# Scheduling the second-half activation transposes into the weight-preparation steps of the first FFN blocks

A Trainium2 kernel in Tile, reviewed for correctness before it was run.

## The reference

~~~python
import math
import jax, jax.numpy as jnp
from jax import lax
import numpy as np
D_MODEL = 1024
BATCH = 1
SEQ = 1024
DEPTH = 1
DEC_BATCH = 8
DEC_SEQ = 4
PAST_LEN = 8192
PAGE_SIZE = 128
H_A = 4
DK_A = 128
DV_A = 128
QK_A = H_A * DK_A
VW_A = H_A * DV_A
QKV_W = 2 * QK_A + VW_A
CONV_A = 4
CHUNK_A = 64
H_B = 4
E_B = 128
DV_B = 128
HE_B = H_B * E_B
VW_B = H_B * DV_B
CHUNK_B = 32
D_FF = 2816
CONV_F = 3
EPS = 1e-6
IN_SPLITS = (QK_A, QK_A, VW_A, H_A, H_A, VW_A, HE_B, HE_B, VW_B, VW_B, D_MODEL, D_MODEL)
N_IN = sum(IN_SPLITS)
kernel_name = "gdn_hgrn2_convffn_hybrid_step"
def _rmsnorm(x, g):
    xf = x.astype(jnp.float32)
    y = xf * lax.rsqrt(jnp.mean(xf * xf, axis=-1, keepdims=True) + EPS) * g.astype(jnp.float32)
    return y.astype(x.dtype)
def _head_rmsnorm(o, g):
    return o * lax.rsqrt(jnp.mean(o * o, axis=-1, keepdims=True) + EPS) * g.astype(jnp.float32)
def _l2norm(x):
    return x * lax.rsqrt(jnp.sum(x * x, axis=-1, keepdims=True) + EPS)
def _causal_conv(x, buf, w):
    width = w.shape[0]
    L = x.shape[1]
    xp = jnp.concatenate([buf.astype(x.dtype), x], axis=1)
    y = xp[:, 0:L] * w[0]
    for j in range(1, width):
        y = y + xp[:, j:j + L] * w[j]
    return y, xp[:, xp.shape[1] - (width - 1):]
def _to_chunks(t, C):
    B, L, H, D = t.shape
    return t.reshape(B, L // C, C, H, D).transpose(1, 0, 3, 2, 4)
def _from_chunks(t):
    n, B, H, C, D = t.shape
    return t.transpose(1, 0, 3, 2, 4).reshape(B, n * C, H, D)
def _gated_delta(q, k, v, beta, g, S0):
    L = q.shape[1]
    C = math.gcd(L, CHUNK_A)
    q, k, v = _to_chunks(q, C), _to_chunks(k, C), _to_chunks(v, C)
    beta = _to_chunks(beta[..., None], C)[..., 0]
    G = jnp.cumsum(_to_chunks(g[..., None], C)[..., 0], axis=-1)
    idx = jnp.arange(C)
    causal = idx[:, None] >= idx[None, :]
    strict = idx[:, None] > idx[None, :]
    decay = jnp.exp(jnp.where(causal, G[..., :, None] - G[..., None, :], -jnp.inf))
    kb = k * beta[..., None]
    lmat = jnp.where(strict, jnp.einsum('nbhid,nbhjd->nbhij', kb, k) * decay, 0.0)
    eye = jnp.eye(C, dtype=q.dtype)
    a_mat = eye + lmat
    T = lax.linalg.triangular_solve(a_mat, jnp.broadcast_to(eye, a_mat.shape), left_side=True, lower=True)
    value = jnp.einsum('nbhij,nbhje->nbhie', T, v * beta[..., None])
    kcd = jnp.einsum('nbhij,nbhjd->nbhid', T, kb * jnp.exp(G)[..., None])
    attn = jnp.einsum('nbhid,nbhjd->nbhij', q, k) * decay
    G_last = G[..., -1]
    qg = q * jnp.exp(G)[..., None]
    kg = k * jnp.exp(G_last[..., None] - G)[..., None]
    def step(S, xs):
        value_n, kcd_n, attn_n, qg_n, kg_n, gl_n = xs
        u = value_n - jnp.einsum('bhcd,bhde->bhce', kcd_n, S)
        o = jnp.einsum('bhcd,bhde->bhce', qg_n, S) + jnp.einsum('bhij,bhje->bhie', attn_n, u)
        S = S * jnp.exp(gl_n)[..., None, None] + jnp.einsum('bhcd,bhce->bhde', kg_n, u)
        return S, o
    S, o = lax.scan(step, S0, (value, kcd, attn, qg, kg, G_last))
    return _from_chunks(o), S
def _hgrn2(q, k, v, logf, S0):
    L = q.shape[1]
    C = math.gcd(L, CHUNK_B)
    q, k, v = _to_chunks(q, C), _to_chunks(k, C), _to_chunks(v, C)
    Bc = jnp.cumsum(_to_chunks(logf, C), axis=-2)
    Bl = Bc[..., -1, :]
    qg = q * jnp.exp(Bc)
    kg = k * jnp.exp(Bl[..., None, :] - Bc)
    idx = jnp.arange(C)
    causal = (idx[:, None] >= idx[None, :])[:, :, None]
    def step(S, xs):
        q_n, k_n, v_n, b_n, qg_n, kg_n, bl_n = xs
        dec = jnp.exp(jnp.where(causal, b_n[..., :, None, :] - b_n[..., None, :, :], -jnp.inf))
        attn = jnp.einsum('bhie,bhje,bhije->bhij', q_n, k_n, dec)
        o = jnp.einsum('bhce,bhev->bhcv', qg_n, S) + jnp.einsum('bhij,bhjv->bhiv', attn, v_n)
        S = S * jnp.exp(bl_n)[..., None] + jnp.einsum('bhce,bhcv->bhev', kg_n, v_n)
        return S, o
    S, o = lax.scan(step, S0, (q, k, v, Bc, qg, kg, Bl))
    return _from_chunks(o), S
def _layer(x, conv_buf, s_delta, s_hgrn, ffn_buf, lb, g_attn, w_in, w_conv_a, a_log, dt_bias,
           g_out_a, w_branch_a, g_out_b, w_branch_b, w_out, g_ffn, w_ffn_gate, w_ffn_up,
           w_ffn_conv, w_ffn_down):
    f32 = jnp.float32
    dt = x.dtype
    B, L, _ = x.shape
    h = _rmsnorm(x, g_attn)
    z = h @ w_in
    offs = np.cumsum(IN_SPLITS)[:-1].tolist()
    qa, ka, va, aa, ba, oga, qb, fb, ib, ogb, gate_a, gate_b = jnp.split(z, offs, axis=-1)
    qkv, new_conv = _causal_conv(jnp.concatenate([qa, ka, va], axis=-1), conv_buf, w_conv_a)
    qkv = jax.nn.silu(qkv.astype(f32))
    q = qkv[..., :QK_A].reshape(B, L, H_A, DK_A)
    k = qkv[..., QK_A:2 * QK_A].reshape(B, L, H_A, DK_A)
    v = qkv[..., 2 * QK_A:].reshape(B, L, H_A, DV_A)
    q = _l2norm(q) * (DK_A ** -0.5)
    k = _l2norm(k)
    beta = jax.nn.sigmoid(ba.astype(f32))
    g = -jnp.exp(a_log.astype(f32)) * jax.nn.softplus(aa.astype(f32) + dt_bias.astype(f32))
    o_a, s_delta_new = _gated_delta(q, k, v, beta, g, s_delta.astype(f32))
    o_a = _head_rmsnorm(o_a, g_out_a) * jax.nn.silu(oga.astype(f32).reshape(B, L, H_A, DV_A))
    y_a = o_a.reshape(B, L, VW_A).astype(dt) @ w_branch_a
    qh = jax.nn.silu(qb.astype(f32)).reshape(B, L, H_B, E_B)
    f = lb + (1.0 - lb) * jax.nn.sigmoid(fb.astype(f32).reshape(B, L, H_B, E_B))
    o_b, s_hgrn_new = _hgrn2(qh, 1.0 - f, ib.astype(f32).reshape(B, L, H_B, DV_B), jnp.log(f), s_hgrn.astype(f32))
    o_b = _head_rmsnorm(o_b, g_out_b) * jax.nn.silu(ogb.astype(f32).reshape(B, L, H_B, DV_B))
    y_b = o_b.reshape(B, L, VW_B).astype(dt) @ w_branch_b
    mix = jax.nn.sigmoid(gate_a) * y_a + jax.nn.sigmoid(gate_b) * y_b
    x = x + (mix @ w_out).astype(dt)
    h2 = _rmsnorm(x, g_ffn)
    gc, new_ffn = _causal_conv(h2 @ w_ffn_gate, ffn_buf, w_ffn_conv)
    x = x + ((jax.nn.silu(gc) * (h2 @ w_ffn_up)) @ w_ffn_down).astype(dt)
    return x, new_conv, s_delta_new, s_hgrn_new, new_ffn
def setup_inputs(seed: int = 0) -> dict:
    key = jax.random.key(seed)
    ks = jax.random.split(key, 24)
    f32 = jnp.float32
    def nrm(k, shape, scale):
        return jax.random.normal(k, shape, f32) * scale
    dt_init = jnp.exp(jax.random.uniform(ks[10], (DEPTH, H_A), f32, math.log(1e-3), math.log(1e-1)))
    return {
        "x_prompt": nrm(ks[0], (BATCH, SEQ, D_MODEL), 1.0),
        "x_sample": nrm(ks[1], (DEC_BATCH, DEC_SEQ, D_MODEL), 1.0),
        "cache_conv_qkv": nrm(ks[2], (DEPTH, DEC_BATCH, CONV_A - 1, QKV_W), 1.0),
        "state_delta": nrm(ks[3], (DEPTH, DEC_BATCH, H_A, DK_A, DV_A), 0.05),
        "state_hgrn": nrm(ks[4], (DEPTH, DEC_BATCH, H_B, E_B, DV_B), 0.1),
        "cache_ffn_conv": nrm(ks[5], (DEPTH, DEC_BATCH, CONV_F - 1, D_FF), 1.0),
        "g_attn": 1.0 + nrm(ks[6], (DEPTH, D_MODEL), 0.02),
        "w_in": nrm(ks[7], (DEPTH, D_MODEL, N_IN), D_MODEL ** -0.5),
        "w_conv_a": nrm(ks[8], (DEPTH, CONV_A, QKV_W), CONV_A ** -0.5),
        "a_log": jnp.log(jax.random.uniform(ks[9], (DEPTH, H_A), f32, 1.0, 16.0)),
        "dt_bias": dt_init + jnp.log(-jnp.expm1(-dt_init)),
        "g_out_a": 1.0 + nrm(ks[11], (DEPTH, DV_A), 0.02),
        "w_branch_a": nrm(ks[12], (DEPTH, VW_A, D_MODEL), VW_A ** -0.5),
        "lb_logits": nrm(ks[13], (DEPTH + 1, HE_B), 0.5),
        "g_out_b": 1.0 + nrm(ks[14], (DEPTH, DV_B), 0.02),
        "w_branch_b": nrm(ks[15], (DEPTH, VW_B, D_MODEL), VW_B ** -0.5),
        "w_out": nrm(ks[16], (DEPTH, D_MODEL, D_MODEL), D_MODEL ** -0.5),
        "g_ffn": 1.0 + nrm(ks[17], (DEPTH, D_MODEL), 0.02),
        "w_ffn_gate": nrm(ks[18], (DEPTH, D_MODEL, D_FF), D_MODEL ** -0.5),
        "w_ffn_up": nrm(ks[19], (DEPTH, D_MODEL, D_FF), D_MODEL ** -0.5),
        "w_ffn_conv": nrm(ks[20], (DEPTH, CONV_F, D_FF), CONV_F ** -0.5),
        "w_ffn_down": nrm(ks[21], (DEPTH, D_FF, D_MODEL), D_FF ** -0.5),
        "g_final": 1.0 + nrm(ks[22], (D_MODEL,), 0.02),
    }
def reference(x_prompt, x_sample, cache_conv_qkv, state_delta, state_hgrn, cache_ffn_conv,
              g_attn, w_in, w_conv_a, a_log, dt_bias, g_out_a, w_branch_a, lb_logits,
              g_out_b, w_branch_b, w_out, g_ffn, w_ffn_gate, w_ffn_up, w_ffn_conv,
              w_ffn_down, g_final):
    f32 = jnp.float32
    lb_all = jnp.cumsum(jax.nn.softmax(lb_logits.astype(f32), axis=0), axis=0)
    xp, xs = x_prompt, x_sample
    Bp = x_prompt.shape[0]
    p_conv, p_delta, p_hgrn, p_ffn = [], [], [], []
    s_conv, s_delta, s_hgrn, s_ffn = [], [], [], []
    for l in range(DEPTH):
        lb = lb_all[l].reshape(H_B, E_B)
        lw = (g_attn[l], w_in[l], w_conv_a[l], a_log[l], dt_bias[l], g_out_a[l], w_branch_a[l],
              g_out_b[l], w_branch_b[l], w_out[l], g_ffn[l], w_ffn_gate[l], w_ffn_up[l],
              w_ffn_conv[l], w_ffn_down[l])
        xp, c1, d1, h1, f1 = _layer(
            xp, jnp.zeros((Bp, CONV_A - 1, QKV_W), xp.dtype), jnp.zeros((Bp, H_A, DK_A, DV_A), f32),
            jnp.zeros((Bp, H_B, E_B, DV_B), f32), jnp.zeros((Bp, CONV_F - 1, D_FF), xp.dtype), lb, *lw)
        xs, c2, d2, h2, f2 = _layer(
            xs, cache_conv_qkv[l], state_delta[l], state_hgrn[l], cache_ffn_conv[l], lb, *lw)
        p_conv.append(c1); p_delta.append(d1); p_hgrn.append(h1); p_ffn.append(f1)
        s_conv.append(c2); s_delta.append(d2); s_hgrn.append(h2); s_ffn.append(f2)
    y_prompt = _rmsnorm(xp, g_final)
    y_sample = _rmsnorm(xs, g_final)
    return (y_prompt, y_sample,
            jnp.stack(p_conv), jnp.stack(p_delta), jnp.stack(p_hgrn), jnp.stack(p_ffn),
            jnp.stack(s_conv), jnp.stack(s_delta), jnp.stack(s_hgrn), jnp.stack(s_ffn))
_drawn_inputs = setup_inputs
def setup_inputs(seed=0):
    import zlib
    import numpy as np
    out = dict(_drawn_inputs(seed))
    spreads = {}
    factors = {'g_out_a': 7.301, 'g_out_b': 8.0, 'g_ffn': 2.76, 'g_final': 2.816}
    for name, (base, spread) in spreads.items():
        noise = np.random.default_rng([zlib.crc32(name.encode()), seed]).standard_normal(out[name].shape)
        drawn = base * np.exp(spread * noise) if base else spread * noise
        out[name] = __import__('jax').numpy.asarray(drawn.astype(out[name].dtype))
    for name, factor in factors.items():
        out[name] = (out[name] * factor).astype(out[name].dtype)
    return out
~~~

## The kernel before

This version read memory that it had not written, or went out of bounds:

~~~text
RuntimeError: Attempt to read data for sbuf tensor hT_9116 (id: 594) accessed memory that's potentially conflicting with
  - olo_8010 (line 57, id: 543)
~~~

Parts that the change does not touch are left out, as marked.

~~~python
from contextlib import ExitStack
import concourse.bass as bass
import concourse.tile as tile
from concourse import mybir
from concourse.masks import make_identity
from concourse._compat import with_exitstack
F32 = mybir.dt.float32
F32R = mybir.dt.float32r
BF16 = mybir.dt.bfloat16
U32 = mybir.dt.uint32
U8 = mybir.dt.uint8
AF = mybir.ActivationFunctionType
ALU = mybir.AluOpType
P = 128
D = 1024
KD = D // P
SEQ = 1024
NBAT = 8
STEP = 4
T = SEQ + NBAT * STEP
NT = 9
NC = 8
BW = 352
NB = 3
NG = 4
GW = 256
H = 4
FF = 2816
NFF = FF // P
EPS = 1e-6
OFF_Q, OFF_K, OFF_V, OFF_AB, OFF_OGA = 0, 512, 1024, 1536, 1544
QT = [(0, 256), (256, 512), (512, 784), (784, T)]
MID = 512
QW = 272
OFF_QB, OFF_FB, OFF_IB, OFF_OGB, OFF_GA, OFF_GB = 2056, 2568, 3080, 3592, 4104, 5128
# ... lines 36 to 38 left out
def hybrid_step(ctx: ExitStack, tc: tile.TileContext, ins, outs):
    nc = tc.nc
    I = ins
    y_p, y_s, cq_p, dl_p, hg_p, fc_p, cq_s, dl_s, hg_s, fc_s = outs
    PSUM = bass.MemoryType.PSUM
    DRAM = bass.MemoryType.DRAM
    const = ctx.enter_context(tc.tile_pool(name="const", bufs=1))
    hbuf = ctx.enter_context(tc.tile_pool(name="hbuf", bufs=1))
    wpool = ctx.enter_context(tc.tile_pool(name="wpool", bufs=2))
    gp = ctx.enter_context(tc.tile_pool(name="gp", bufs=2))
    psd = ctx.enter_context(tc.tile_pool(name="psd", bufs=4, space=PSUM))
    psm = ctx.enter_context(tc.tile_pool(name="psm", bufs=4, space=PSUM))
    dram = ctx.enter_context(tc.tile_pool(name="dram", bufs=1, space=DRAM))
    def PSD(name="pd"):
        return psd.tile([P, 512], F32, name=name, tag="pd")
    def PSM(name="pm"):
        return psm.tile([P, 512], F32, name=name, tag="pm")
    def hslot(i, shape, dt, name):
        return hbuf.tile(shape, dt, name=name, tag=f"h{i}")
    ident = const.tile([P, P], F32, name="ident")
    make_identity(nc, ident)
    pexp = const.tile([P, 2, 9], F32, name="pexp")
# ... lines 61 to 70 left out
    def w8(name):
        return wpool.tile([P, KD, 256], F32R, name=name, tag="w8", bufs=5)
    def wraw():
        return wpool.tile([P, KD, P], F32, name="wraw", bufs=4)
# ... lines 75 to 96 left out
    NS = NBAT * STEP
# ... lines 98 to 139 left out
    def norm(t, xt, g_bc, work, xn, sq=None):
        n = rows(t)
        ss = work.tile([P, 1], F32, name="ss", bufs=4)
        rs = work.tile([P, 1], F32, name="rs", bufs=4)
# ... lines 144 to 160 left out
    qkv_d = dram.tile([3, H, P, SEQ], F32, name="qkv_d")
    qf_d = dram.tile([2, H, P, SEQ], F32, name="qf_d")
    vb_d = dram.tile([SEQ, H * P], F32, name="vb_d")
    og_d = [dram.tile([H, P, SEQ], F32, name=f"og_d{x}") for x in range(2)]
    oT_d = [dram.tile([H, P, T], F32, name=f"oT_d{x}") for x in range(2)]
    sg_d = [dram.tile([KD, P, T], F32, name=f"sg_d{x}") for x in range(2)]
    dU = dram.tile([NG, 32, 32, 32], F32, name="dU")
    dX = dram.tile([NG, 32, 32, 32], F32, name="dX")
    def conv_proj(W, j, width, wT, cacheT, out_cache, dst, dst_s, zp, src=None):
# ... lines 170 to 172 left out
        z = zp.tile([P, zw], F32, name="z", tag="z")
# ... lines 174 to 188 left out
        co = zp.tile([P, cw], F32, name="co", tag="z")
# ... lines 190 to 196 left out
    def store_conv_cache(src, ntile, r, dst_p, dst_s, pool, tag):
        npad = dst_p.shape[0]
        for k0 in range(0, ntile, 4):
# ... lines 200 to 204 left out
            rowt = pool.tile([r, 4 * P], F32, name="rowt", tag=tag)
# ... lines 206 to 209 left out
    mixc = mixc_x.enter_context(tc.tile_pool(name="mixc", bufs=1))
    cwT = mixc.tile([P, 12, 28], F32, name="cwT")
    fwT = const.tile([P, NFF, 19], F32, name="fwT")
    lbT = const.tile([P, H, 2], F32, name="lbT")
    cout = mixc.tile([P, 12, 27], F32, name="cout")
    qkv_s = mixc.tile([P, 3, H, 32], F32, name="qkv_s")
    done = set()
    def qkv_work(W, j, kind, h, zp=None):
        ti = (4, 0, 8)[kind] + h
        t = gp.tile([P, T], F32, name="sl")
# ... lines 220 to 224 left out
    ini = start.enter_context(tc.tile_pool(name="init", bufs=1))
    n1 = start.enter_context(tc.tile_pool(name="n1", bufs=3))
    g_bc = ini.tile([P, D], F32, name="g_bc")
    wab = ini.tile([P, KD, 16], F32R, name="wab")
    rab = ini.tile([P, KD, 8], F32, name="rab")
    xts = {}
    def load_x(t):
        xts[t] = n1.tile([P, D], F32, name="xt", bufs=6)
        nc.sync.dma_start(out=xts[t][:rows(t)], in_=x_rows(t))
    def norm1(t):
        xn = n1.tile([P, D], F32, name="xn", bufs=3)
# ... lines 236 to 251 left out
    abT = ini.tile([16, T], F32, name="abT")
# ... lines 253 to 269 left out
    cw = ini.tile([28, 1536], F32, name="cw")
# ... lines 271 to 292 left out
    fw = ini.tile([19, FF], F32, name="fw")
    nc.sync.dma_start(out=fw[0:16, :], in_=I["cache_ffn_conv"].rearrange("l b t c -> (l b t) c"))
    nc.sync.dma_start(out=fw[16:19, :], in_=I["w_ffn_conv"].rearrange("l t c -> (l t) c"))
    lr = ini.tile([2, 512], F32, name="lr")
    nc.sync.dma_start(out=lr, in_=I["lb_logits"])
    ga_c = const.tile([P, 2], F32, name="ga_c")
    nc.sync.dma_start(out=ga_c[:, 0:1], in_=I["g_out_a"].rearrange("l (p o) -> p (l o)", o=1))
    nc.sync.dma_start(out=ga_c[:, 1:2], in_=I["g_out_b"].rearrange("l (p o) -> p (l o)", o=1))
    ald = const.tile([P, 2, H], F32, name="ald")
# ... lines 302 to 315 left out
    ab = mixc.tile([P, NT, 8], F32, name="ab")
# ... lines 317 to 327 left out
    ones = mixc.tile([P, P], F32, name="ones")
    nc.gpsimd.memset(ones, 1.0)
    eem = mixc.tile([P, 2, P], F32, name="eem")
# ... lines 331 to 334 left out
    slow = mixc.tile([P, P], F32, name="slow")
    nc.gpsimd.affine_select(out=slow, in_=ones, pattern=[[-1, P]], compare_op=ALU.is_ge, fill=0.0,
                            base=-1, channel_multiplier=1)
    NBLK = P // STEP
    bm = mixc.tile([P, NBLK, STEP], F32, name="bm")
# ... lines 340 to 344 left out
    m96 = mixc.tile([96, NBAT], F32, name="m96")
    for i in range(3):
        nc.gpsimd.tensor_copy(m96[32 * i:32 * i + 32, :], bm[32 * i:32 * i + 32, NBAT * i:NBAT * (i + 1), 0])
    eem_s = mixc.tile([P, 2, P], F32, name="eem_s")
    for k in range(2):
        nc.gpsimd.tensor_tensor(eem_s[:, k, :], eem[:, k, :], bmf, ALU.mult)
    slow_s = mixc.tile([P, P], F32, name="slow_s")
    nc.gpsimd.tensor_tensor(slow_s, slow, bmf, ALU.mult)
    last_s = mixc.tile([P, NBLK, STEP], F32, name="last_s")
    nc.gpsimd.memset(last_s, 0.0)
    nc.gpsimd.tensor_copy(last_s[:, :, STEP - 1], bm[:, :, STEP - 1])
    lmask_u = mixc.tile([P, 5, 64], U8, name="lmask_u")
    with tc.tile_pool(name="lm", bufs=1) as lmp:
        lmask = lmp.tile([P, 5, 64], F32, name="lmask")
# ... lines 359 to 369 left out
    nea = mixc.tile([P, H], F32, name="nea")
    nc.scalar.activation(nea, ald[:, 0, :], AF.Exp)
    nc.vector.tensor_scalar(nea, nea, -1.0, None, op0=ALU.mult)
    lb = mixc.tile([P, 2, H], F32, name="lb")
    lmx = mixc.tile([P, H], F32, name="lmx")
    le = mixc.tile([P, H, 2], F32, name="le")
# ... lines 376 to 382 left out
    gcol = mixc.tile([P, NT, H], F32, name="gcol")
    beta = mixc.tile([P, NT, H], F32, name="beta")
    eG = mixc.tile([P, NC, H], F32, name="eG")
    neG = mixc.tile([P, NC, H], F32, name="neG")
    eGl = mixc.tile([P, NC, H], F32, name="eGl")
    eGl_s = mixc.tile([P, H, NBAT], F32, name="eGl_s")
    gb_s = mixc.tile([P, 2], F32, name="gb_s")
    eG_s = mixc.tile([P, 2], F32, name="eG_s")
    def decay_beta():
        nc.scalar.activation(beta, ab[:, :, 4:8], AF.Sigmoid)
        uy = mp.tile([P, 4, NT, H], F32, name="uy", tag="z")
# ... lines 394 to 413 left out
        gm = mixc.tile([P, NBLK], F32, name="gm")
# ... lines 415 to 429 left out
    mp = mixp.enter_context(tc.tile_pool(name="mix", bufs=2))
    qf_s = mp.tile([P, 2, H, 32], F32, name="qf_s", bufs=1)
    og_s = mp.tile([P, 2, H, 32], F32, name="og_s", bufs=1)
    vb_s = mp.tile([P, P], F32, name="vb_s", bufs=1)
    junk = mp.tile([P, P], BF16, name="junk", bufs=1)
    def os_tile(shape, name):
        return mp.tile(shape, F32, name=name, tag="os", bufs=4)
# ... lines 437 to 441 left out
    def act_work(W, j, func, dst, dst_s, key, post=None):
        t = gp.tile([P, T], F32, name="sl")
# ... lines 444 to 463 left out
    def gate_work(W, j, x, d):
        t = gp.tile([P, T], F32, name="sg", tag="sl")
        yield from proj_cm(W, j, P, lambda nb, ps: nc.scalar.activation(t[:, nb * BW:(nb + 1) * BW], ps, AF.Sigmoid))
        nc.scalar.dma_start(out=sg_d[x][d], in_=t)
    def ib_work():
        for q in range(2):
            hi, lo = w_in_pair(OFF_IB + q * 256, OFF_IB + q * 256 + P)
            for t in range(NT):
                n = rows(t)
                if t == NC - 1:
                    hs = mp.tile([P, KD, 2 * NS], F32R, name="hs", tag="um", bufs=1)
# ... lines 475 to 477 left out
                if t < NC:
                    mm3(ps[:n, :256], hhi[:, :, t * P:t * P + n], hlo[:, :, t * P:t * P + n], hi, lo,
                        [(k, k) for k in range(KD)])
                    if t % 4 == 0:
                        vt = gp.tile([P, T], F32, name="vt", tag="sl")
# ... lines 483 to 487 left out
                else:
                    mm_s(ps[:, :256], hs, hi, lo, [(k, k) for k in range(KD)])
                    vt = gp.tile([P, T], F32, name="vts", tag="sl")
# ... lines 491 to 498 left out
    def pair(c0, c1, f0, f1):
        W = w_in_pair(c0, c1)
# ... lines 501 to 526 left out
    def sample_load(src, h, g):
        Sb = mp.tile([P, 4, P], F32, name="Sb")
        nc.sync.dma_start(out=Sb, in_=src[0, 4 * g:4 * g + 4, h].rearrange("b d e -> d b e"))
        return Sb
    def sample_products(src, cols, nk):
        ps = PSM()
        pv = ps[:, :nk * P].rearrange("p (a h b t) -> p a h b t", a=nk, h=H, t=STEP)
        for h in range(H):
            for g in range(2):
                Sb = sample_load(src, h, g)
                for b in range(4):
                    ts = slice(STEP * (4 * g + b), STEP * (4 * g + b + 1))
                    nc.tensor.matmul(pv[:, :, h, 4 * g + b, :], Sb[:, b, :], cols[:, :, h, ts], start=True, stop=True)
                yield 0.2
        sT = mp.tile([P, 2, P], F32, name="sT", bufs=1)
# ... lines 542 to 546 left out
    def sample_update(src, dst, keys, u, scale):
        ks = mp.tile([P, 2, P], F32R, name="ksp", tag="sT", bufs=1)
        ks = [ks[:, 0, :], ks[:, 1, :]]
        us = [mp.tile([P, P], F32R, name="usp", tag=tag, bufs=1) for tag in ("t1_s", "U2_s")]
# ... lines 551 to 553 left out
        for h in range(H):
            hs = slice(32 * h, 32 * h + 32)
            st = mp.tile([P, 2, P], F32R, name="st", tag="UA_s", bufs=1)
# ... lines 557 to 560 left out
            for g in range(2):
                Sb = sample_load(src, h, g)
                gs = slice(4 * g, 4 * g + 4)
                um = mp.tile([P, 4, P], F32R, name="um", bufs=1)
# ... lines 565 to 575 left out
    def gdn_group(g, St):
        gs = slice(g * GW, (g + 1) * GW)
        c0 = 2 * g
        x3 = mp.tile([P, 2, H, GW], F32, name="x3", tag="x3", bufs=1)
# ... lines 580 to 587 left out
        kvt = mp.tile([P, 8, 2, P], F32, name="kvt", bufs=1)
        UA = mp.tile([P, 8, 2, P], F32, name="UA", bufs=1)
        sst = mp.tile([P, 2, 8], F32, name="sst")
# ... lines 591 to 598 left out
        pr = mp.tile([P, 8], F32, name="pr")
        sk = mp.tile([P, 8], F32, name="sk")
        eq = mp.tile([P, 8], F32, name="eq")
        kgs = mp.tile([P, 8], F32, name="kgs")
# ... lines 603 to 607 left out
        for p0 in range(0, 8, 4):
            EE = os_tile([P, 4, P], "EE")
            ps = PSM()
            for p in range(p0, p0 + 4):
                cc, h = pairs[p]
                A = mp.tile([P, P], F32, name="A")
# ... lines 614 to 632 left out
        X = os_tile([P, 8, 32], "X")
# ... lines 634 to 651 left out
        Xd = mp.tile([P, 8, 32], F32, name="Xd", bufs=1)
        Yd = mp.tile([P, 8, 32], F32, name="Yd", bufs=1)
        XW = mp.tile([P, 8, 64], F32, name="XW", bufs=1)
        W5 = mp.tile([P, 8, 32], F32, name="W5", bufs=1)
# ... lines 656 to 700 left out
        oss = mp.tile([P, 8], F32, name="pss")
        for cc in range(2):
# ... lines 703 to 707 left out
            else:
# ... lines 709 to 713 left out
                yv = mp.tile([P, H, P], F32, name="yv", bufs=1)
                t1 = mp.tile([P, H, P], F32, name="t1", bufs=1)
# ... lines 716 to 722 left out
            ut = mp.tile([P, H, P], F32, name="ut", bufs=1)
# ... lines 724 to 729 left out
            Sn = mp.tile([P, H, P], F32, name="St")
# ... lines 731 to 743 left out
        og = mp.tile([P, H, GW], F32, name="og", tag="z")
# ... lines 745 to 750 left out
    def gdn_sample():
        def T1(name, w=P):
            return mp.tile([P, w], F32, name=name, bufs=1)
        kvt = mp.tile([P, 2, P], F32, name="kvt_s", bufs=1)
# ... lines 755 to 769 left out
        A = T1("A_s")
# ... lines 771 to 773 left out
        EE = mp.tile([P, 2, P], F32, name="EE_s", tag="sT", bufs=1)
# ... lines 775 to 780 left out
        UA = mp.tile([P, 2, P], F32, name="UA_s", bufs=1)
# ... lines 782 to 804 left out
        yv, t1, ut = mp.tile([P, P], F32, name="yv_s", tag="U2_s", bufs=1), T1("t1_s"), T1("ut_s")
# ... lines 806 to 813 left out
        o_sb = mp.tile([P, 1, P], F32, name="o_s", tag="A_s", bufs=1)
        nc.vector.tensor_tensor(o_sb[:, 0, :], po[:, 0:P], t1, ALU.add)
        oss = mp.tile([P, 8], F32, name="pss_s", bufs=1)
# ... lines 817 to 885 left out
    def hgrn_group(g, St, attn):
        gs = slice(g * GW, (g + 1) * GW)
        need(("vb", 0), ("vb", 1), *[("qf", k, h) for k in range(2) for h in range(H)])
        qf = mp.tile([P, 2, H, GW], F32, name="qf", tag="x3", bufs=1)
        for kind in range(2):
            nc.sync.dma_start(out=qf[:, kind], in_=qf_d[kind, :, :, gs].rearrange("h p t -> p h t"))
        vB = mp.tile([P, 2, H, P], F32, name="vB", tag="UA", bufs=1)
# ... lines 893 to 905 left out
        oss = mp.tile([P, 8], F32, name="pss")
        for cc in range(2):
# ... lines 908 to 917 left out
            Sn = mp.tile([P, H, P], F32, name="St")
# ... lines 919 to 928 left out
        og = mp.tile([P, H, GW], F32, name="og", tag="z")
# ... lines 930 to 935 left out
    def hgrn_sample():
        need(("vb", 0), ("vb", 1), *[("qf", k, h) for k in range(2) for h in range(H)])
        def T1(name, tag, w=P):
            return mp.tile([P, w], F32, name=name, tag=tag, bufs=1)
# ... lines 940 to 955 left out
        o_sb = mp.tile([P, 1, P], F32, name="o_s", tag="A_s", bufs=1)
        nc.vector.tensor_tensor(o_sb[:, 0, :], po[:, 0:P], t1, ALU.add)
        oss = mp.tile([P, 8], F32, name="pss_s", bufs=1)
# ... lines 959 to 1004 left out
    attn = mp.tile([P, 8, P], F32, name="attn", tag="kvt", bufs=1)
# ... lines 1006 to 1013 left out
    x1_d = dram.tile([T, D], F32, name="x1_d")
    act_d = dram.tile([NFF, P, T], F32, name="act_d")
    post = ctx.enter_context(tc.tile_pool(name="post", bufs=1))
    mA = post.tile([P, 2, KD, 2 * QW], F32R, name="mA", tag="mA")
    x1s = post.tile([32, D], F32, name="x1s")
    nc.sync.dma_start(out=x1s, in_=x_rows(NC))
    raw = post.tile([P, 2 * H, T], F32, name="raw", tag="mB")
# ... lines 1021 to 1034 left out
    mB = post.tile([P, 2, KD, 2 * QW], F32R, name="mB", tag="mB")
# ... lines 1036 to 1040 left out
    rp = rpx.enter_context(tc.tile_pool(name="res", bufs=3))
    with tc.tile_pool(name="br", bufs=1) as bp:
        for d0 in range(0, KD, 2):
            hi, lo = load_w([[(H, wba[:, d * P:(d + 1) * P]), (H, wbb[:, d * P:(d + 1) * P])] for d in (d0, d0 + 1)])
            ds = slice(d0, d0 + 2)
            for b0, b1 in QT:
                bs = slice(b0, b1)
                n = b1 - b0
                sga = gp.tile([P, T], F32, name="sga", tag="sl")
                sgb = bp.tile([P, 2, QW], F32, name="sgb")
# ... lines 1051 to 1062 left out
    HK = KD // 2
    def wino_weights(w, f0):
# ... lines 1065 to 1073 left out
        def pair_tile(name):
            t = gp.tile([P, T], F32, name=name, tag="sl")
# ... lines 1076 to 1091 left out
    WOF = ((0, 0), (1, 0), (1, HK), (2, 0), (0, HK), (2, HK), (3, 0))
    def wino(W, X, n, gt, steps, c11, c12, c21, c22):
# ... lines 1094 to 1103 left out
        def tmp(name):
            return gt.tile([P, QW], F32, name=name)[:, :n]
# ... lines 1106 to 1127 left out
        next(steps, None)
    F0 = hslot(0, [P, KD * T], F32, "F0")
    x1 = F0[:, :NC * D].rearrange("p (t d) -> p t d", d=D)
    hT = hslot(1, [P, KD * T], F32, "hT")
    hA = hT[:, :KD * MID].rearrange("p (k t) -> p k t", k=KD)
    hB = hT[:, KD * MID:].rearrange("p (k t) -> p k t", k=KD)
    def x1t(t):
        return x1[:, t, :] if t < NC else x1s
    msp = rpx.enter_context(tc.tile_pool(name="msp", bufs=1))
    g2 = msp.tile([P, D], F32, name="g2")
    nc.scalar.dma_start(out=g2, in_=I["g_ffn"].broadcast_to([P, D]))
    ms = msp.tile([P, KD, 2 * NS], F32R, name="ms")
    nc.scalar.copy(out=ms[:, :, 0:NS], in_=mB[:, 0, :, MID:].bitcast(F32))
    nc.scalar.copy(out=ms[:, :, NS:], in_=mB[:, 1, :, MID:].bitcast(F32))
    w_out = I["w_out"].rearrange("l k n -> (l k) n")
    xr = I["x_prompt"].rearrange("b (t p) d -> p (b t) d", p=P)
    wg = I["w_ffn_gate"].rearrange("l k n -> (l k) n")
    wu = I["w_ffn_up"].rearrange("l k n -> (l k) n")
    wd = I["w_ffn_down"].rearrange("l k n -> (l k) n")
    def norm2(t):
        n = rows(t)
        sq = gp.tile([P, T], F32, name="sq", tag="sl")[:, :D]
        xt = x1t(t)
        nc.scalar.dma_start(out=x1_d[t * P:t * P + n, :], in_=xt[:n])
        norm(t, xt, g2, const, xt, sq)
    def to_raw(t):
        n = rows(t)
        dst, c0 = (hA, t * P) if t * P < MID else (hB, t * P - MID)
        for g in range(2):
            ps = PSM()
            pv = ps.rearrange("p (k n) -> p k n", k=4)
            for k in range(4):
                nc.tensor.transpose(out=pv[:, k, :n], in_=x1t(t)[:n, (4 * g + k) * P:(4 * g + k + 1) * P],
                                    identity=ident[:n, :n])
            nc.scalar.copy(out=dst[:, 4 * g:4 * g + 4, c0:c0 + n], in_=pv[:, :, :n])
    def wino_acts(src, n, tb, ops):
        b11, b12, b21, b22 = (src[:, k:k + HK, c:c + n] for k in (0, HK) for c in (0, n))
        t1, t2, t4 = (tb[:, i * HK * n:(i + 1) * HK * n].rearrange("p (k t) -> p k t", t=n) for i in range(3))
        split(*ops[0], b11)
        nc.vector.tensor_tensor(t1, b12, b11, ALU.subtract)
        nc.vector.tensor_tensor(t2, b22, t1, ALU.subtract)
        yield
        split(*ops[1], t2)
        nc.gpsimd.tensor_tensor(b12, b22, b12, ALU.subtract)
        yield
        split(*ops[2], t1)
        nc.gpsimd.tensor_tensor(t4, b21, t2, ALU.subtract)
        yield
        split(*ops[3], b12)
        yield
        split(*ops[4], b21)
        yield
        split(*ops[5], b22)
        yield
        split(*ops[6], t4)
        yield
    def first_weights():
        g = wino_weights(wg, 0)
        return next(g), g
    for q in range(4):
        hi, lo = load_w([[(KD, w_out[:, c:c + P])] for c in (q * 256, q * 256 + P)])
        qs = slice(q * 256, (q + 1) * 256)
        if q == 3:
            Wn, gen_n = first_weights()
        for t in range(NT):
            n = rows(t)
            if t % 2 == 0 and t < NC:
                res = rp.tile([P, 2, 256], F32, name="res")
                nc.sync.dma_start(out=res, in_=xr[:, t:t + 2, qs])
            ps = PSD()
            if t < NC:
                ks = slice(0, KD)
                mm3(ps[:, :256], mcols(0, ks, t * P, t * P + n), mcols(1, ks, t * P, t * P + n), hi, lo,
                    [(k, k) for k in range(KD)])
                nc.vector.tensor_tensor(x1[:, t, qs], res[:, t % 2], ps[:, :256], ALU.add)
            else:
                mm_s(ps[:, :256], ms, hi, lo, [(k, k) for k in range(KD)])
                for r in range(2):
                    nc.vector.tensor_tensor(x1s[:, qs], x1s[:, qs], ps[r * NS:(r + 1) * NS, :256], ALU.add)
            if q == 3:
                norm2(t)
                if 3 <= t < 7:
                    to_raw(t - 3)
                if t in (4, 5):
                    next(gen_n)
                if t == 6:
                    o1 = post.tile([P, 2, KD, 2 * QW], F32R, name="o1", tag="mA")
                    o1 = o1.rearrange("p a k t -> p (a k t)").rearrange("p (i s k t) -> p i s k t", i=4, s=2, k=HK)
                    opsA = [(o1[:, i, 0, :, :256], o1[:, i, 1, :, :256]) for i in range(4)]
                    opsA += [None] * 3
                    genA = wino_acts(hA, 256, hT[:, KD * MID:], opsA)
                    for _ in range(2):
                        next(genA)
    for _ in range(2):
        next(genA)
    o2 = post.tile([P, 2, KD, 2 * QW], F32R, name="o2", tag="mB")
    o2 = o2.rearrange("p a k t -> p (a k t)").rearrange("p (i s k t) -> p i s k t", i=4, s=2, k=HK)
    for i in range(3):
        opsA[4 + i] = (o2[:, i, 0, :, :256], o2[:, i, 1, :, :256])
    opsB = [((o1 if i < 4 else o2)[:, i % 4, 0, :, :], (o1 if i < 4 else o2)[:, i % 4, 1, :, :]) for i in range(7)]
    rpx.close()
    fpx = ExitStack()
    fp = fpx.enter_context(tc.tile_pool(name="ff", bufs=1, reuse_waits="tile"))
    gt = fpx.enter_context(tc.tile_pool(name="gt", bufs=2, reuse_waits="tile"))
    fout = fp.tile([P, NFF, 18], F32, name="fout")
    zc = fp.tile([P, NFF, 2], F32, name="zc")
    ZW = 2 + MID + NBAT * 6
    NCH = NFF // 2
    def room(o, n):
        return F0[:, o:o + n]
    zb = [room(i * 2 * ZW, 2 * ZW).rearrange("p (f t) -> p f t", f=2) for i in range(2)]
    co = room(4 * ZW, 2 * ZW).rearrange("p (f t) -> p f t", f=2)
    gab = [room(6 * ZW + i * 4 * QW, 2 * 2 * QW).rearrange("p (f t) -> p f t", f=2) for i in range(2)]
    HB = 2 * 2 * QW
    gab = [room(6 * ZW + i * HB, HB).rearrange("p (f t) -> p f t", f=2) for i in range(2)]
    ab_ = [room(6 * ZW + (2 + i) * HB, HB).rearrange("p (f t) -> p f t", f=2) for i in range(2)]
    def gate(f0, half, X, W, steps, ga, z):
        n = (256, QW)[half]
        w = 2 * n
        ns = 0 if half == 0 else NS
        np_ = n - ns
        zs = z[:, :, 2 + MID:].rearrange("p f (b t) -> p f b t", t=6)
        if half == 0:
            nc.gpsimd.memset(z[:, :, 0:2], 0.0)
        else:
            nc.gpsimd.tensor_copy(z[:, :, 0:2], zc[:, f0:f0 + 2, :])
            for f in range(2):
                nc.gpsimd.tensor_copy(zs[:, f, :, 0:2], fwT[:, f0 + f, 0:16].rearrange("p (b t) -> p b t", t=2))
        def q2(f, op):
            op(z[:, f, 2 + n:2 + n + np_], slice(0, np_), None)
            if ns:
                op(zs[:, f, :, 2:], slice(np_, n), STEP)
        def cut(a, c, t):
            a = a[:, c]
            return a if t is None else a.rearrange("p (b t) -> p b t", t=t)
        wino(W, X, n, gt, steps,
             lambda x: nc.scalar.copy(out=z[:, 0, 2:2 + n], in_=x),
             lambda u, x: q2(0, lambda o, c, t: nc.vector.tensor_tensor(o, cut(u, c, t), cut(x, c, t), ALU.add)),
             lambda u, x: nc.vector.tensor_tensor(z[:, 1, 2:2 + n], u, x, ALU.add),
             lambda u, m: q2(1, lambda o, c, t: nc.gpsimd.tensor_tensor(o, cut(u, c, t), cut(m, c, t), ALU.add)))
        if half == 0:
            nc.gpsimd.tensor_copy(zc[:, f0:f0 + 2, :], z[:, :, MID:MID + 2])
        else:
            nc.gpsimd.tensor_copy(fout[:, f0:f0 + 2, 0:2], z[:, :, MID:MID + 2])
            for f in range(2):
                nc.gpsimd.tensor_copy(fout[:, f0 + f, 2:].rearrange("p (b t) -> p b t", t=2), zs[:, f, :, STEP:])
        cw = MID if half == 0 else ZW - 2
        for f in range(2):
            wT = fwT[:, f0 + f, 16:19]
            nc.scalar.activation(co[:, f, :cw], z[:, f, 0:cw], AF.Copy, scale=wT[:, 0:1])
            for q in (1, 2):
                nc.vector.scalar_tensor_tensor(co[:, f, :cw], z[:, f, q:q + cw], wT[:, q:q + 1], co[:, f, :cw],
                                               ALU.mult, ALU.add)
        nc.scalar.activation(ga[:, :, :MID], co[:, :, :MID], AF.Silu)
        if ns:
            for f in range(2):
                cs = co[:, f, MID:cw].rearrange("p (b t) -> p b t", t=6)[:, :, 2:]
                nc.scalar.activation(ga[:, f, MID:].rearrange("p (b t) -> p b t", t=STEP), cs, AF.Silu)
    def up(f0, half, X, W, steps, ga, a):
        n = (256, QW)[half]
        w = 2 * n
        t0 = half * MID
        wino(W, X, n, gt, steps,
             lambda x: nc.vector.tensor_tensor(a[:, 0, :n], x, ga[:, 0, :n], ALU.mult),
             lambda u, x: nc.vector.tensor_tensor(a[:, 0, n:w], u, x, ALU.add),
             lambda u, x: nc.vector.tensor_tensor(a[:, 1, :n], u, x, ALU.add),
             lambda u, m: nc.gpsimd.tensor_tensor(a[:, 1, n:w], u, m, ALU.add))
        nc.vector.tensor_tensor(a[:, 0, n:w], a[:, 0, n:w], ga[:, 0, n:w], ALU.mult)
        nc.vector.tensor_tensor(a[:, 1, :w], a[:, 1, :w], ga[:, 1, :w], ALU.mult)
        nc.scalar.dma_start(out=act_d[f0:f0 + 2, :, t0:t0 + w].rearrange("f p t -> p f t"), in_=a[:, :, :w])
    todo = [(half, f0, k) for half in range(2) for f0 in range(0, NFF, 2) for k in range(2)]
    for _ in gen_n:
        pass
    queue = []
    def fetch(i):
        if i < len(todo):
            g = wino_weights((wg, wu)[todo[i][2]], todo[i][1])
            queue.append((next(g), g))
    fetch(1)
    W = Wn
    late = []
    for i, (half, f0, k) in enumerate(todo):
        fetch(i + 2)
        Wnext, gn = queue.pop(0) if queue else (None, iter(()))
        if i == 0:
            def mixed(gn):
                for _ in range(2):
                    next(genA)
                next(gn)
                yield
                next(genA)
                next(gn)
                yield
                next(gn)
                yield
                next(gn)
                yield
            gn = mixed(gn)
        elif i == 1:
            def mixed1(gn):
                for t in (4, 5, 6, 7, 8):
                    to_raw(t)
                    if t < 8:
                        next(gn)
                        yield
            gn = mixed1(gn)
        elif half == 0 and i == NCH * 2 - 1:
            genB = wino_acts(hB, QW, hT[:, :KD * MID], opsB)
            def mixedB(gn):
                next(gn)
                yield
                next(genB)
                next(genB)
                next(gn)
                yield
                next(genB)
                next(gn)
                yield
                next(genB)
                next(gn)
                yield
            gn = mixedB(gn)
        X = opsA if half == 0 else opsB
        n2 = (i // 2) % 2
        if k == 0:
            gate(f0, half, X, W, gn, gab[n2], zb[n2])
        else:
            up(f0, half, X, W, gn, gab[n2], ab_[n2])
        if half == 0 and i == NCH * 2 - 1:
            for _ in genB:
                pass
        W = Wnext
    store_conv_cache(fout, NFF, 18, fc_p[0, 0], fc_s.rearrange("l b t c -> (l b t) c"), gt, "rowt")
    fpx.close()
    fp = ctx.enter_context(tc.tile_pool(name="ffd", bufs=2, reuse_waits="tile"))
    acc = hslot(0, [P, KD * T], F32, "acc")
    x1 = acc[:, :NC * D].rearrange("p (t d) -> p t d", d=D)
    act = hslot(1, [P, 8 * T], F32R, "act")
    ahi = act[:, :4 * (T + NS)].rearrange("p (k t) -> p k t", k=4)
    alo = act[:, 4 * (T + NS):].rearrange("p (k t) -> p k t", k=4)
    fin = {}
    def load_down(f0):
        hi = w8("whi")
        lo = w8("wlo")
        hv = hi.rearrange("p a b -> p (a b)").rearrange("p (k n) -> p k n", n=D)
        lv = lo.rearrange("p a b -> p (a b)").rearrange("p (k n) -> p k n", n=D)
        for k in range(2):
            rv = wraw().rearrange("p a b -> p (a b)")
            nc.sync.dma_start(out=rv, in_=wd[(f0 + k) * P:(f0 + k + 1) * P, :])
            split(hv[:, k, :], lv[:, k, :], rv)
        return hv, lv
    def load_act(ch):
        s0 = 2 * (ch % 2)
        r = fp.tile([P, 2, T], F32, name="ra")
        nc.sync.dma_start(out=r, in_=act_d[2 * ch:2 * ch + 2].rearrange("f p t -> p f t"))
        nc.scalar.copy(out=ahi[:, s0:s0 + 2, :T], in_=r)
        hv = ahi[:, s0:s0 + 2].bitcast(F32)
        nc.vector.tensor_tensor(alo[:, s0:s0 + 2, :SEQ], r[:, :, :SEQ], hv[:, :, :SEQ], ALU.subtract)
        nc.vector.tensor_tensor(ahi[:, s0:s0 + 2, T:], r[:, :, SEQ:], hv[:, :, SEQ:T], ALU.subtract)
    def down(ch, dh, dl):
        s0 = 2 * (ch % 2)
        for t in [NC] + list(range(NC)):
            n = rows(t)
            ts = slice(t * P, t * P + n)
            for q in range(2):
                qs = slice(q * 512, (q + 1) * 512)
                ps = PSD()
                if t < NC:
                    mm3(ps, ahi[:, s0:s0 + 2, ts], alo[:, s0:s0 + 2, ts], dh[:, :, qs], dl[:, :, qs], [(0, 0), (1, 1)])
                    if ch:
                        nc.vector.tensor_tensor(x1[:, t, qs], x1[:, t, qs], ps, ALU.add)
                    else:
                        nc.scalar.copy(out=x1[:, t, qs], in_=ps)
                else:
                    mm_s(ps, ahi[:, s0:s0 + 2, SEQ:], dh[:, :, qs], dl[:, :, qs], [(0, 0), (1, 1)])
                    for r in range(2):
                        nc.vector.tensor_tensor(x1s[:, qs], x1s[:, qs], ps[r * NS:(r + 1) * NS], ALU.add)
            if 1 <= ch <= 4 and t < NC and t // 2 == ch - 1:
                nc.gpsimd.tensor_tensor(x1[:, t, :], x1[:, t, :], x1r[:, t, :D], ALU.add)
            if ch == NCH - 1:
                yt = fin["y"][:, t, :D] if t < NC else gp.tile([P, T], F32, name="yts", tag="sl")[:, :D]
                norm(t, x1t2(t), fin["g"], const, yt, fin["sq"][:, t % 4, :D])
                dst = y_p.rearrange("b s d -> (b s) d")[t * P:(t + 1) * P, :] if t < NC else \
                    y_s.rearrange("b s d -> (b s) d")
                nc.sync.dma_start(out=dst, in_=yt[:n])
    def x1t2(t):
        return x1[:, t, :] if t < NC else x1s
    nc.sync.dma_start(out=x1s, in_=x1_d[SEQ:, :])
    x1r = post.tile([P, KD, 2 * 2 * QW], F32, name="x1r", tag="mA")
    nc.sync.dma_start(out=x1r[:, :, :D], in_=x1_d[:SEQ, :].rearrange("(t p) d -> p t d", p=P))
    fin["sq"] = post.tile([P, KD, 2 * 2 * QW], F32, name="sq", tag="mB")
    fin["g"] = fin["sq"][:, 4, :D]
    nc.scalar.dma_start(out=fin["g"], in_=I["g_final"].rearrange("(o d) -> o d", o=1).broadcast_to([P, D]))
    Wd = load_down(0)
    load_act(0)
    for ch in range(NCH):
        if ch + 1 < NCH:
            Wn = load_down(2 * ch + 2)
            load_act(ch + 1)
        else:
            fin["y"] = post.tile([P, KD, 2 * 2 * QW], F32, name="y", tag="mA")
        down(ch, *Wd)
        Wd = Wn
_INS = ["x_prompt", "x_sample", "cache_conv_qkv", "state_delta", "state_hgrn", "cache_ffn_conv", "g_attn", "w_in",
        "w_conv_a", "a_log", "dt_bias", "g_out_a", "w_branch_a", "lb_logits", "g_out_b", "w_branch_b", "w_out",
        "g_ffn", "w_ffn_gate", "w_ffn_up", "w_ffn_conv", "w_ffn_down", "g_final"]
_OUTS = [(1, 1024, 1024), (8, 4, 1024), (1, 1, 3, 1536), (1, 1, 4, 128, 128), (1, 1, 4, 128, 128), (1, 1, 2, 2816),
         (1, 8, 3, 1536), (1, 8, 4, 128, 128), (1, 8, 4, 128, 128), (1, 8, 2, 2816)]
def kernel(**inputs):
    import numpy as np
    import concourse.bacc as bacc
    from concourse.bass_utils import run_bass_kernel_spmd
    nc = bacc.Bacc("TRN2", target_bir_lowering=False, num_devices=1, dynamic_dma_scratch_size=512)
    arrays, ins, outs = {}, {}, []
    for name in _INS:
        a = np.ascontiguousarray(inputs[name])
        arrays[f"in_{name}"] = a
        ins[name] = nc.dram_tensor(f"in_{name}", a.shape, mybir.dt.from_np(a.dtype), kind="ExternalInput").ap()
    for i, shape in enumerate(_OUTS):
        outs.append(nc.dram_tensor(f"out_{i}", shape, F32, kind="ExternalOutput").ap())
    with tile.TileContext(nc) as tc:
        hybrid_step(tc, ins, outs)
    r = run_bass_kernel_spmd(nc, [arrays], core_ids=[0])
    return tuple(r.results[0][f"out_{i}"] for i in range(len(_OUTS)))
~~~

## The change

The FFN's gate and up projections run as seven-product block multiplications over two token halves. The normalised activations in `x1` are transposed into `hT`: tiles 0 to 3 go to `hA` and tiles 4 to 8 to `hB`. Since `hB` first serves as scratch for preparing the first half's operands, its transposes are spread over the steps of trip `i == 1`, interleaved with splitting the next weights. The change regroups these transposes into four steps, with the last prompt tile and the sample tile sharing the fourth, so that every part of `hB` is filled by the end of that trip.

~~~diff
--- before.py
+++ after.py
@@ -1324,13 +1324,13 @@
                 yield
             gn = mixed(gn)
         elif i == 1:
             def mixed1(gn):
-                for t in (4, 5, 6, 7, 8):
-                    to_raw(t)
-                    if t < 8:
-                        next(gn)
-                        yield
+                for ts in ((4,), (5,), (6,), (7, 8)):
+                    for t in ts:
+                        to_raw(t)
+                    next(gn)
+                    yield
             gn = mixed1(gn)
         elif half == 0 and i == NCH * 2 - 1:
             genB = wino_acts(hB, QW, hT[:, :KD * MID], opsB)
             def mixedB(gn):
~~~

## The check

The check is the build for the chip, then a run in the instruction-level simulator with its race detector on. The run must end, and the outputs must be finite and agree with the reference within bounds. The ways it can end:

A. it passes
B. a data race: two accesses to the same memory (SBUF, PSUM or DRAM) that nothing orders, a PSUM bank conflict among them
C. a semaphore race: a wait that different increments can meet, or an increment or clear that is not ordered with a wait and can change what the wait sees
D. deadlock or hang: instructions wait on each other for ever, whether the build finds the cycle, the simulator stops, or the run times out
E. NaN or inf turns up in an output or on the way
F. wrong values: finite, but they differ from the reference by more than the check allows
G. a read of memory that was never written or still holds another tile's data, or an access out of bounds
H. the build refuses the kernel: no space, an operand or instruction that the hardware rules do not allow, or a check of the builder such as low-precision accumulation
I. the chip stops the program with an error

## The review, before the run

**The earlier error.** `mixed` and `mixedB` each yield four times, and nothing drains `gn` after a trip. This implies that `wino` pulls four steps, although its body is mostly hidden. The old `mixed1` reached `to_raw(8)` only on a fifth pull, so columns 512..543 of `hB` stayed unwritten. `genB` then read bytes that still belonged to `olo`.

The new grouping `((4,), (5,), (6,), (7, 8))` makes four steps with four `next(gn)` calls. Tile 8 has `c0 = 512` and `n = 32`, which completes `hB` (8 × 544). This cause is closed.

**hT scratch.** `genA` uses 3·4·256 = 3072 elements of the `hB` area. Its seven steps are pulled 2 + 2 + 2 + 1 and end in trip 0, before `to_raw(4)`. `genB` uses 3·4·272 = 3264 of the 4096 elements in `hA`, which is dead by then. Both are safe.

**F0, the place that deserves the least trust.** `x1 = F0[:, :NC * D]` holds the normalised rows, because `norm2` writes in place. Tile t occupies elements 1024t to 1024t + 1023. The FFN work buffers are plain views of the same tile, with `ZW` = 562 and `HB` = 1088:
- `zb[0]` is 0..1124 and `zb[1]` is 1124..2248.
- `co` is 2248..3372.
- `gab[0]` is 3372..4460 and `gab[1]` is 4460..5548.
- `ab_[0]` is 5548..6636 and `ab_[1]` is 6636..7724.

Tiles 0 to 3 were transposed in the `q == 3` loop, so overwriting elements 0..4096 does no harm. Tiles 4 to 7 are still needed in trip 1.

Trip 0 calls `gate` with `gab[0]` and ends in `nc.scalar.activation(ga[:, :, :MID], co[:, :, :MID], AF.Silu)`. Its row f = 1 starts at 3372 + 544 = 3916 and runs to 4428. Tile 4 begins at 4096, so features 0..331 of token rows 512..639 are replaced by silu values.

Only in trip 1 does `to_raw(4)` transpose F0[4096:5120]. It therefore puts gate outputs into `hB` in place of a third of the features.

Tile orders by program order within one tile. It makes the transpose wait for the activation, so there is no race and no ownership error, only stale meaning. All bytes are initialised and finite.

Trip 1 also writes `ab_[0]`, which covers parts of tiles 5 and 6. Whether their transposes come first depends on hidden lines of `wino`, but tile 4 is lost in any case.

The damage reaches gate and up for rows 512..639, plus two later rows through the convolution, and then `y_prompt`. A third of a 1024-long contraction is foreign data, so the error is far above rounding. The residual survives, because `x1_d` was stored before normalisation. The sample path reads `x1s` and is not hit by this overlap.

**opsA against opsB in trip 21.** `genB` overwrites `o1` slots 0..3 while `wino` still multiplies with `opsA`. This is right only if the hidden product order uses those slots first. A slip here would also give wrong values.

**PSUM.** The fourth step takes four `PSM` tiles in succession. Each is freed by its own scalar copy, so the four slots rotate. No cycle appears.

**z, zc and fout.** In half 1, columns 0:2, 2:274, 274:514 and all sample sextets of `z` are written before the convolution. Safe.

**Down phase.** `x1s` is reloaded after `to_raw(8)` has read it. `act` splits into 4352 + 4096 = 8448 elements. `x1r` and `y` share `mA`, and `x1r` is last read at `ch == 4`. Safe.

**Build.** Only existing instruction kinds are added, and the previous version reached the simulator.

Chances: A 3%, B 3%, C 1%, D 2%, E 1%, F 85%, G 4%, H 1%, I 0%.

Forecast: F.

## The result

The version gave wrong values.

~~~text
output 0 (1, 1024, 1024): relative error 5.047e-01 (under 2e-2 is asked for); farthest at (0, 742, 510): -7.763923645019531 for 4.799520492553711
output 1 (8, 4, 1024): relative error 1.666e-06 (under 2e-2 is asked for); farthest at (3, 3, 174): -1.7619102001190186 for -1.7619317770004272
output 2 (1, 1, 3, 1536): relative error 4.540e-07 (under 2e-2 is asked for); farthest at (0, 0, 1, 752): -2.2174079418182373 for -2.2174057960510254
output 3 (1, 1, 4, 128, 128): relative error 2.704e-06 (under 2e-2 is asked for); farthest at (0, 0, 1, 1, 6): 0.466447114944458 for 0.4664524793624878
output 4 (1, 1, 4, 128, 128): relative error 1.356e-06 (under 2e-2 is asked for); farthest at (0, 0, 0, 61, 42): 0.4835638403892517 for 0.4835703670978546
output 5 (1, 1, 2, 2816): relative error 1.746e-06 (under 2e-2 is asked for); farthest at (0, 0, 0, 466): 0.4666566848754883 for 0.4666776955127716
output 6 (1, 8, 3, 1536): relative error 4.843e-07 (under 2e-2 is asked for); farthest at (0, 0, 1, 539): 2.314018964767456 for 2.3140156269073486
output 7 (1, 8, 4, 128, 128): relative error 1.899e-06 (under 2e-2 is asked for); farthest at (0, 2, 0, 55, 106): 0.8294910192489624 for 0.8294968008995056
output 8 (1, 8, 4, 128, 128): relative error 1.284e-06 (under 2e-2 is asked for); farthest at (0, 5, 1, 78, 10): -2.1041855812072754 for -2.1041769981384277
output 9 (1, 8, 2, 2816): relative error 1.344e-06 (under 2e-2 is asked for); farthest at (0, 1, 1, 1767): -7.6878862380981445 for -7.687865734100342
~~~

## The repair

A later version passed the same check. Against the failing version:

~~~diff
--- before.py
+++ after.py
@@ -1305,38 +1305,34 @@
             queue.append((next(g), g))
     fetch(1)
     W = Wn
     late = []
     for i, (half, f0, k) in enumerate(todo):
         fetch(i + 2)
         Wnext, gn = queue.pop(0) if queue else (None, iter(()))
         if i == 0:
             def mixed(gn):
-                for _ in range(2):
-                    next(genA)
+                for _ in genA:
+                    pass
+                next(gn)
+                to_raw(4)
+                yield
+                to_raw(5)
                 next(gn)
                 yield
-                next(genA)
+                to_raw(6)
                 next(gn)
                 yield
-                next(gn)
-                yield
+                to_raw(7)
+                to_raw(8)
                 next(gn)
                 yield
             gn = mixed(gn)
-        elif i == 1:
-            def mixed1(gn):
-                for ts in ((4,), (5,), (6,), (7, 8)):
-                    for t in ts:
-                        to_raw(t)
-                    next(gn)
-                    yield
-            gn = mixed1(gn)
         elif half == 0 and i == NCH * 2 - 1:
             genB = wino_acts(hB, QW, hT[:, :KD * MID], opsB)
             def mixedB(gn):
                 next(gn)
                 yield
                 next(genB)
                 next(genB)
                 next(gn)
                 yield
~~~

## Which parts matter

Each of these was run through the same check:

- only the part of the repair at lines 1314 to 1322 (from `for _ in range(2):`) of the failing version: gave wrong values, as before
- only the part of the repair at lines 1326 to 1333 (from `elif i == 1:`) of the failing version: read memory that it had not written, or went out of bounds ("RuntimeError: Attempt to read data for sbuf tensor hT_9116 (id: 594) accessed memory that's potentially conflicting with /   - olo_8010 (line 57, id: 543)")

## Why

The fault is the lifetime of the normalised rows in `F0`. `x1 = F0[:, :NC * D]` holds prompt tile t at elements 1024t to 1024t + 1023. `norm2` writes there in place, and `to_raw(t)` reads it. The FFN buffers `zb`, `co`, `gab` and `ab_` are `room(...)` views of the same `F0`.

The `q == 3` loop transposes only tiles 0 to 3 (`if 3 <= t < 7: to_raw(t - 3)`). The failing version transposes tiles 4 to 8 in trip `i == 1`, after trip 0 has run `gate`. With `ZW` = 562 and `HB` = 1088, `gab[0]` starts at 3372. Its second row starts at 3372 + 544 = 3916. After `wino` returns in trip 0, `nc.scalar.activation(ga[:, :, :MID], co[:, :, :MID], AF.Silu)` fills that row up to element 4427. Tile 4 starts at 4096, so its features 0 to 331 become silu values before `to_raw(4)` reads them.

Trip 1 is an `up` call on `ab_[0]`, which covers 5548 to 6635. Its writes to `a` lie partly inside `wino`, which also pulls the transposing steps. Tile 5 is 5120 to 6143. The farthest error is at row 742, and 742 - 640 = 102 puts it in tile 5. So at least part of tile 5 was also transposed after being overwritten. In trip 1 the only buffer reaching it is `ab_[0]`, since `gab[1]` is first written in trip 2.

The outputs that stayed right fit this account:
- Outputs 1 and 9 agree to about 1e-6. The sample tile comes from `x1s`, outside `F0`, and its transpose did run by the fourth step. The change therefore cured the earlier unwritten-read message.
- Output 5 agrees to 1.7e-6. It holds gate rows 1022 and 1023, in tile 7 (7168 to 8191). The only FFN view that reaches tile 7 is `ab_[1]`, first written in trip 3.
- Outputs 2 to 4 and 6 to 8 are produced before the FFN.

No checker objected because the overwritten rows lie in one initialised tile, and conflicting accesses to it follow program order. The program order itself was wrong. The version before had the same late transposes and stopped earlier on the unwritten columns.

The repair runs `to_raw(4)` to `to_raw(8)` in the four steps of trip 0. These steps are pulled inside `wino`, and the Silu comes after `wino`. Up to then trip 0 writes only `zb[0]` (0 to 1123) in `F0`, and `co` ends at 3371, so the rows of tiles 4 to 7 are intact. `for _ in genA: pass` must come first because `genA` uses `hT[:, KD * MID:]`, the area of `hB`, as scratch. Deleting `mixed1` removes the second, late transposition. This is a cure; nothing is silenced.

The partial runs show that both hunks are needed. With only the trip 0 hunk, `mixed1` transposes again from overwritten rows and replaces good columns of `hB`; values stay wrong. With only the deletion, tiles 4 to 8 are never transposed, and `genB` reads bytes of `hT` that still belong to `olo`.

The places of the `next(gn)` calls do not look like part of the cure: trip 0 still makes four, and in trip 1 `wino` pulls the weight steps directly. Not settled: how much of tiles 5 and 6 was damaged and by which write of `up`, since `wino` is mostly left out. Whether another split of the five transposes over trip 0 would serve is not run.

## On a chip

Yes, it would give the same kind of wrong `y_prompt` on a chip with no error raised, because the instructions in their proper order transpose gate and up results in place of activations. This rests on the code and the reported values; no chip run is shown.

## The review in hindsight

The review was right. The deciding step was to lay out the views of `F0` in numbers and compare them with the 1024-element rows of `x1`: "Tile 4 begins at 4096, so features 0..331 of token rows 512..639 are replaced by silu values." It then set that write, in trip 0, against `to_raw(4)` in trip 1. It also explained correctly why neither the race detector nor the ownership check would speak, and that the sample path would be spared.

One statement was too narrow: "The damage reaches gate and up for rows 512..639, plus two later rows through the convolution". The farthest error is at row 742, in tile 5. Just before, the review had left tiles 5 and 6 open because `wino` is hidden. The visible lambdas of `up` already showed writes to `ab_[0]` inside `wino`, where the transposing steps are pulled too, so the row range should have been left open as well.

The doubt about `opsA` against `opsB` in trip 21 came to nothing: the repair leaves that code as it is and passes.

## What to carry to other kernels

When work is moved later in a software pipeline, list the element range of its source and every write to that range between the old and the new place. Where several buffers are hand-cut views of one tile, do this with numbers, since Tile keeps conflicting accesses in program order, and neither it nor the race detector can tell that the order is wrong. When a first error such as an unwritten read is cured, check the same data's source again, since that error can hide a second fault behind it.
